# Output projection, first part: waits and instruction order between the turned attention copies into mixT and the hi/lo splits of the activations

A Trainium2 kernel in raw Bass, reviewed for correctness before it was run.

## The reference

~~~python
import math
import jax, jax.numpy as jnp
from jax import lax
import numpy as np
D_MODEL = 1024
BATCH = 1
SEQ = 1024
DEPTH = 1
HEAD_DIM = 64
POOL_WINDOWS = (2, 4, 8, 16)
POOL_GROUP_DIM = D_MODEL // 16
POOL_DIM = len(POOL_WINDOWS) * POOL_GROUP_DIM
ATTN_GROUPS = ((128, 1), (512, 4), (2048, 16))
N_ATTN_HEADS = (D_MODEL - POOL_DIM) // HEAD_DIM
HEADS_PER_GROUP = N_ATTN_HEADS // len(ATTN_GROUPS)
ATTN_DIM = N_ATTN_HEADS * HEAD_DIM
D_MIX = POOL_DIM + ATTN_DIM
D_IN = POOL_DIM + 3 * ATTN_DIM
D_FF = 64 * int(math.ceil(8 * D_MODEL / (3 * 64)))
RMS_EPS = 1e-6
kernel_name = "hymba_pool_dilated_alibi_macaron"
def alibi_slopes():
    s = np.array([2.0 ** (-8.0 * (i + 1) / N_ATTN_HEADS) for i in range(N_ATTN_HEADS)], np.float32)
    return jnp.asarray(s)
def rmsnorm(x, g):
    xf = x.astype(jnp.float32)
    y = xf * lax.rsqrt(jnp.mean(xf * xf, axis=-1, keepdims=True) + RMS_EPS)
    return (y * g.astype(jnp.float32)).astype(x.dtype)
def swiglu(h, w_gate, w_up, w_down):
    return (jax.nn.silu(h @ w_gate) * (h @ w_up)) @ w_down
def pool_mixer(u, w_lin, scale):
    B, S, _ = u.shape
    G = len(POOL_WINDOWS)
    uf = u.astype(jnp.float32).reshape(B, S, G, POOL_GROUP_DIM)
    csum = jnp.concatenate([jnp.zeros((B, 1, G, POOL_GROUP_DIM), jnp.float32),
                            jnp.cumsum(uf, axis=1)], axis=1)
    t = jnp.arange(S)
    outs = []
    for g, w in enumerate(POOL_WINDOWS):
        lo = jnp.clip(t - w // 2, 0, S)
        hi = jnp.clip(t - w // 2 + w, 0, S)
        cg = csum[:, :, g]
        win_sum = jnp.take(cg, hi, axis=1) - jnp.take(cg, lo, axis=1)
        mean = win_sum / (hi - lo).astype(jnp.float32)[None, :, None]
        outs.append(mean - uf[:, :, g])
    y = jnp.stack(outs, axis=2).astype(u.dtype)
    y = jnp.einsum('bsgc,gce->bsge', y, w_lin)
    return y.reshape(B, S, POOL_DIM) * scale
def dilated_window_attention(q, k, v, window, dilation, slopes):
    B, S, H, Dh = q.shape
    n_side = (window // 2) // dilation
    blk = n_side
    L = S // dilation
    nb = -(-L // blk)
    Lp = nb * blk
    def to_sub(a):
        return a.reshape(B, L, dilation, H, Dh).transpose(0, 2, 1, 3, 4).reshape(B * dilation, L, H, Dh)
    def windows(a):
        a = jnp.pad(to_sub(a), ((0, 0), (blk, Lp - L + blk), (0, 0), (0, 0)))
        a = a.reshape(-1, nb + 2, blk, H, Dh)
        return jnp.concatenate([a[:, :-2], a[:, 1:-1], a[:, 2:]], axis=2)
    qs = jnp.pad(to_sub(q), ((0, 0), (0, Lp - L), (0, 0), (0, 0))).reshape(-1, nb, blk, H, Dh)
    kw, vw = windows(k), windows(v)
    rel = jnp.arange(3 * blk)[None, :] - blk - jnp.arange(blk)[:, None]
    key_idx = (jnp.arange(nb)[:, None] - 1) * blk + jnp.arange(3 * blk)[None, :]
    valid = (jnp.abs(rel) <= n_side)[None] & ((key_idx >= 0) & (key_idx < L))[:, None, :]
    dist = (jnp.abs(rel) * dilation).astype(jnp.float32)
    bias = -slopes.astype(jnp.float32)[:, None, None] * dist[None]
    s = jnp.einsum('znqhd,znkhd->znhqk', qs, kw).astype(jnp.float32) * (Dh ** -0.5)
    s = jnp.where(valid[None, :, None], s + bias[None, None], -jnp.inf)
    m = jnp.max(s, axis=-1, keepdims=True)
    p = jnp.exp(s - m)
    den = jnp.sum(p, axis=-1)
    o = jnp.einsum('znhqk,znkhd->znqhd', p, vw.astype(jnp.float32))
    den_t = jnp.swapaxes(den, 2, 3)
    o = o / den_t[..., None]
    lse = jnp.swapaxes(m[..., 0], 2, 3) + jnp.log(den_t)
    def from_sub(a):
        a = a.reshape((B, dilation, Lp) + a.shape[3:])[:, :, :L]
        a = jnp.swapaxes(a, 1, 2)
        return a.reshape((B, S) + a.shape[3:])
    return from_sub(o), from_sub(lse)
def attention_mixer(q, k, v):
    B, S = q.shape[:2]
    slopes = alibi_slopes()
    outs, lses = [], []
    for gi, (window, dilation) in enumerate(ATTN_GROUPS):
        hs = slice(gi * HEADS_PER_GROUP, (gi + 1) * HEADS_PER_GROUP)
        o, lse = dilated_window_attention(q[:, :, hs], k[:, :, hs], v[:, :, hs],
                                          window, dilation, slopes[hs])
        outs.append(o)
        lses.append(lse)
    alpha = jax.nn.softmax(jnp.stack(lses, axis=0), axis=0)
    o = jnp.concatenate([outs[g] * alpha[g][..., None] for g in range(len(ATTN_GROUPS))], axis=2)
    return o.reshape(B, S, ATTN_DIM).astype(q.dtype)
def setup_inputs(seed: int = 0) -> dict:
    key = jax.random.key(seed)
    ks = jax.random.split(key, 20)
    f32 = jnp.float32
    def nrm(k, shape, fan_in):
        return jax.random.normal(k, shape, f32) * (fan_in ** -0.5)
    def gain(k, n):
        return 1.0 + 0.02 * jax.random.normal(k, (DEPTH, n), f32)
    return {
        "x": jax.random.normal(ks[0], (BATCH, SEQ, D_MODEL), f32),
        "g_ffn1_pre": gain(ks[1], D_MODEL),
        "w1_gate": nrm(ks[2], (DEPTH, D_MODEL, D_FF), D_MODEL),
        "w1_up": nrm(ks[3], (DEPTH, D_MODEL, D_FF), D_MODEL),
        "w1_down": nrm(ks[4], (DEPTH, D_FF, D_MODEL), D_FF),
        "g_ffn1_post": gain(ks[5], D_MODEL),
        "g_mix_pre": gain(ks[6], D_MODEL),
        "w_in": nrm(ks[7], (DEPTH, D_MODEL, D_IN), D_MODEL),
        "w_pool_lin": nrm(ks[8], (DEPTH, len(POOL_WINDOWS), POOL_GROUP_DIM, POOL_GROUP_DIM), POOL_GROUP_DIM),
        "pool_scale": gain(ks[9], POOL_DIM),
        "w_out": nrm(ks[10], (DEPTH, D_MIX, D_MODEL), D_MIX),
        "g_mix_post": gain(ks[11], D_MODEL),
        "g_ffn2_pre": gain(ks[12], D_MODEL),
        "w2_gate": nrm(ks[13], (DEPTH, D_MODEL, D_FF), D_MODEL),
        "w2_up": nrm(ks[14], (DEPTH, D_MODEL, D_FF), D_MODEL),
        "w2_down": nrm(ks[15], (DEPTH, D_FF, D_MODEL), D_FF),
        "g_ffn2_post": gain(ks[16], D_MODEL),
    }
def reference(x, g_ffn1_pre, w1_gate, w1_up, w1_down, g_ffn1_post, g_mix_pre, w_in,
              w_pool_lin, pool_scale, w_out, g_mix_post, g_ffn2_pre, w2_gate, w2_up,
              w2_down, g_ffn2_post):
    B, S, _ = x.shape
    for l in range(DEPTH):
        x = x + 0.5 * rmsnorm(swiglu(rmsnorm(x, g_ffn1_pre[l]), w1_gate[l], w1_up[l], w1_down[l]),
                              g_ffn1_post[l])
        h = rmsnorm(x, g_mix_pre[l])
        z = h @ w_in[l]
        u = z[..., :POOL_DIM]
        qkv = z[..., POOL_DIM:].reshape(B, S, 3, N_ATTN_HEADS, HEAD_DIM)
        a_pool = pool_mixer(u, w_pool_lin[l], pool_scale[l])
        a_attn = attention_mixer(qkv[:, :, 0], qkv[:, :, 1], qkv[:, :, 2])
        mix = jnp.concatenate([a_pool.astype(x.dtype), a_attn.astype(x.dtype)], axis=-1) @ w_out[l]
        x = x + rmsnorm(mix, g_mix_post[l])
        x = x + 0.5 * rmsnorm(swiglu(rmsnorm(x, g_ffn2_pre[l]), w2_gate[l], w2_up[l], w2_down[l]),
                              g_ffn2_post[l])
    return x
_drawn_inputs = setup_inputs
def setup_inputs(seed=0):
    import zlib
    import numpy as np
    out = dict(_drawn_inputs(seed))
    spreads = {}
    factors = {'g_ffn1_pre': 3.802,
     'g_ffn1_post': 5.631,
     'g_mix_pre': 3.698,
     'pool_scale': 12.003,
     'g_mix_post': 11.96,
     'g_ffn2_pre': 20.5,
     'g_ffn2_post': 36.563}
    for name, (base, spread) in spreads.items():
        noise = np.random.default_rng([zlib.crc32(name.encode()), seed]).standard_normal(out[name].shape)
        drawn = base * np.exp(spread * noise) if base else spread * noise
        out[name] = __import__('jax').numpy.asarray(drawn.astype(out[name].dtype))
    for name, factor in factors.items():
        out[name] = (out[name] * factor).astype(out[name].dtype)
    return out
~~~

## The kernel before

This version passed the check below.

Parts that the change does not touch are left out, as marked.

~~~python
from contextlib import ExitStack
import numpy as np
import concourse.bass as bass
from concourse import mybir
F32 = mybir.dt.float32
F32R = mybir.dt.float32r
ALU = mybir.AluOpType
ACT = mybir.ActivationFunctionType
AX = mybir.AxisListType
P = 128
SEQ, D = 1024, 1024
HALF = SEQ // 2
HT = HALF // P
NT = SEQ // P
DT = D // P
FF = 64 * -(-8 * D // (3 * 64))
HEAD = 64
NGROUP, HPG = 3, 4
POOL_DIM = D // 4
POOL_WINDOWS = (2, 4, 8, 16)
DILATION = (1, 4, 16)
N_HEADS = NGROUP * HPG
SIDE = 64
RMS_EPS = 1e-6
QK_SCALE = HEAD ** -0.5
MASKED = 1e30
NTILES = NGROUP * NT
PAD = max(POOL_WINDOWS) // 2
SLOPES = [float(np.float32(2.0 ** (-8.0 * (i + 1) / N_HEADS))) for i in range(N_HEADS)]
STAT_EXP = 7
POOL_STEPS = 1 + 2 * (2 + 4) + 4 * len(POOL_WINDOWS)
GP, PAIRS, PROD, HALF_D = 10, 11, 7, DT // 2
UNITS = 2 * GP
TAIL0 = 2 * P * GP
TAIL = FF - TAIL0 - P
X_T, Y_T, Z_T = range(3)
FIRST_G = [(X_T, 0), (Y_T, 0), (Z_T, 0)], [(Z_T, 1), (X_T, 1), (Y_T, 1)]
FIRST_M = [(0, 0), (1, 0), (0, 4), (1, 4), (0, 3), (1, 3), (0, 2), (1, 2), (0, 1), (1, 1), (0, 5), (1, 5), (0, 6), (1, 6)]
M_ORDER = FIRST_M + [(n, k) for n in range(2, UNITS) for k in range(PROD)]
M_STEPS = len(M_ORDER)
G_STEPS, D_STEPS = M_STEPS + 6, PAIRS * PROD
M_FRONT = 4
M_AT = {nk: m + 3 if m < M_FRONT else m + 6 for m, nk in enumerate(M_ORDER)}
TAIL_AT = {(X_T, 0): 0, (Y_T, 0): 1, (Z_T, 0): 2, (Z_T, 1): 7, (X_T, 1): 8, (Y_T, 1): 9}
TAIL_BANK = {(X_T, 0): 7, (Y_T, 0): 6, (Z_T, 0): 7, (Z_T, 1): 1, (X_T, 1): 5, (Y_T, 1): 1}
FIRST_STEPS = M_AT[2, 0]
G_BANK = (0, 1, 2, 3, 0, 1, 3)
OP_A11, OP_A12, OP_S2, OP_S3, OP_S1, OP_A22, OP_S4 = range(7)
OP_A21 = OP_S2
X_OP = (OP_A11, OP_S2, OP_S3, OP_S1, OP_A12, OP_A22, OP_S4)
T_AT = {1: 1, 2: 2, 3: 0, 5: 3}
T_USER = (3, 1, 2, 5)
T_LIST = [(0, 0), (0, 1), (1, 0), (0, 2), (1, 2), (0, 3), (1, 1), (1, 3)]\
    + [(n, t) for n in range(2, UNITS) for t in (0, 2, 1, 3)]
T_NO = {nt: i + 1 for i, nt in enumerate(T_LIST)}
POST_LIST = [(0, 1), (0, 2), (0, 3), (1, 1), (1, 2), (1, 3), (0, 4), (1, 4), (0, 5), (1, 5)]\
    + [(n, e) for n in range(2, UNITS) for e in range(1, 6)]
POST_NO = {ne: i + 1 for i, ne in enumerate(POST_LIST)}
POSTS = len(POST_LIST)
TURN2_AFTER = {0: 0, 1: 1, 3: 2, 4: 3}
TURN1_BANK, TURN2_BANK = (6, 0, 2, 4), (2, 0, 2, 6)
S_LIST = [(o, i) for o in (OP_S3, OP_S1, OP_S2, OP_S4) for i in range(HT)]
S_NO = {x: i + 1 for i, x in enumerate(S_LIST)}
N_S = len(S_LIST)
B11, B12, B21, B22 = range(4)
T_DOWN = [(B22,), (B21, "+", B22), (B21, "-", B11), (B12, "-", B22), (B21,), (B11,), (B12,)]
D_BANK = (4, 0, 0, 4, 0, 4, 0)
ON_TOP = (2, 6)
SUM_AT = [sum(1 for t in T_DOWN[:q] if len(t) == 3) for q in range(PROD + 1)]
D_SUMS = SUM_AT[-1] * PAIRS
AHEAD = {4: 0, 6: 1}
U_SUMS = [(0, "+", 1), (2, "+", 1), (2, "-", 0), (0, "+", 3), (3, "-", 1)]
H_OF = (7, 8, 1, 0, 4, 5, 6)
C11, C12, C21, C22 = range(4)
ACT_EVAC = [((C11, -1.0), (C12, 1.0)), ((C21, -1.0),), (), ((C22, 1.0),), (), (), ()]
DVE_EVAC = [(), (), ((C11, "+"), (C21, "+")), ((C12, "+"),), ((C11, "+"),), ((C21, "+"), (C22, "-")), ((C22, "+"),)]
W_GROUPS = [(0, 1), (1, 2), (2, 5), (5, 8), (8, 11)]
SQ1_AT, Z_AT, NEW_AT, SQ2_AT, NORM_AT = (0, 1, 2, 3), (2, 4, 6, 9), (3, 5, 7, 10), (4, 6, 8, 11), (6, 8, 10, 13)
TURN_AT, TURN_BANK, LO_AT, EVAC_AT = (14, 15, 17, 18), (4, 6, 4, 6), (15, 16, 18, 19), (11, 12, 12, 13)
RING, ST = 6, 6
RAW_SLOTS = 4
IN_UNITS = (POOL_DIM + 3 * N_HEADS * HEAD) // P
OUT_UNITS = DT
OUT_TILES = [(0, 1), (2, 3, 4), (5, 6, 7)]
# ... lines 85 to 88 left out
D_SLOT = (1, 2, 0)
_groups = [2 + 6 * a + 2 * g + e for g in range(NGROUP) for a in range(3) for e in range(2)]
IN_COLS = [_groups + [0, 1], [0, 1] + _groups]
Q_FFN, Q_MIX = (0, 16), 8
R_FFN, R_MIX = (0, 16), 8
OUT_SQ1, OUT_NEW, OUT_SQ2 = (7, 8, 16, 17, 19), (8, 9, 17, 18, 21), (9, 10, 18, 19, 22)
OUT_NORM, OUT_TURN = (10, 11, 19, 20), (12, 14, 20, 22)
EARLY = len(OUT_SQ1)
FILL, FILL_BANK = (6, 0, 8, 3, 14), (5, 5, 5, 5, 6)
STEPS = NTILES + 3
SCHEDULE = {
# ... lines 100 to 115 left out
AFTER_IN = [("outw", 1), ("nat", 0), ("v", 12), ("step", 19), ("v", 13), ("pool", 0), ("step", 20), ("v", 14), ("pool", 1),
            ("step", 21), ("xh", 0), ("v", 15), ("pool", 2), ("step", 22), ("xl", 0), ("pool", 3), ("stat", 23),
            ("step", 23), ("unit", 0), ("stat", 24), ("xh", 1), ("step", 24), ("nat", 1), ("step", 25), ("step", 26)]
SCORES_FIRST = 19
LAST_VALUES = 2
OUT_EARLY = OUT_UNITS - 1
V_NO, POOL_NO = (*range(12), 15, 16, 18, 20), (17, 19, 21, 22)
STAT_NO = {12: (1, 0), 13: (1, 1), 23: (2, 0), 24: (2, 1)}
TR_NAT, TR_ROWS, TR_COEF, TR_END = (14, 25), 26, 32, 43
TURNED_IN = {2: (30, 31), 3: (33, 34), 4: (35, 36), 5: (37, 38), 6: (39, 40), 7: (41, 42)}
TR_BANK = [4 + b % 4 for b in range(8)] + [7] * 7 + [5, 7] * 5 + [5] + [7, 4, 5, 6] + [7, 4, 5] + [6, 7, 4, 5] * 2 + [6, 7]
TR_ON_DVE = (1, 3, 5, 7, 9, 11, 14, 15, 20, 25, 31, 32, 34, 36, 38, 40, 42)
TR_ON_ACT = [b not in TR_ON_DVE for b in range(TR_END)]
# ... lines 129 to 146 left out
def layer_program(nc, io, out, xs1, xs2):
    hd = nc.dram_tensor("hd_dram", (PROD, PAIRS, P, HALF), F32).ap()
    ctx = ExitStack()
    with ctx:
        def sb(name, shape, dt=F32):
            return ctx.enter_context(nc.sbuf_tensor(name, shape, dt))
        def over(kb, name, shape, dt=F32):
            with ExitStack() as st:
                if kb:
                    st.enter_context(nc.sbuf_tensor("in_front_of_" + name, [P, 256 * kb], F32))
                return st.enter_context(nc.sbuf_tensor(name, shape, dt))
        def sem(name):
            return ctx.enter_context(nc.semaphore(name))
# ... lines 160 to 177 left out
        with ExitStack() as st:
            st.enter_context(nc.sbuf_tensor("in_front_of_wins", [P, 4 * D], F32))
            wins = [st.enter_context(nc.sbuf_tensor(f"win{n}", [P, PAD + SEQ], F32)) for n in (0, 1)]
# ... lines 181 to 215 left out
        with ExitStack() as st:
            st.enter_context(nc.sbuf_tensor("in_front_of_probsT", [P, 136 * 256 + 2 * (PAD + SEQ)], F32))
            probsT = st.enter_context(nc.sbuf_tensor("probsT", [P, 2, 2, HPG * P], F32))
# ... lines 219 to 224 left out
        ps = ctx.enter_context(nc.psum_tensor("ps", [P, 8, 512], F32))
# ... lines 226 to 384 left out
        def x_stored(eng, r):
            eng.wait_ge(x_out[r % 2], 16 * (r // 2 + 1))
        def tr_copied(eng, b):
            on_act = TR_ON_ACT[b]
            eng.wait_ge(tr_act if on_act else tr_dve, sum(1 for a in TR_ON_ACT[:b + 1] if a == on_act))
# ... lines 390 to 405 left out
        def copy_o(copy, l, c):
            g, w, b = (l - 2) // 2, l % 2, TURNED_IN[l][c]
            copy(b, natural(mixT[:, 2 + 2 * g + w, :], g, c), as_permuted(ps[:, TR_BANK[b], :], g))
        def scale_out(eng, g, w):
# ... lines 410 to 535 left out
        def _(act):
# ... lines 537 to 777 left out
                                x_load(R_FFN[p] + i + 2)
                            if p == 0:
                                sq2(Q_MIX + i, junk_d[:, :])
                        if p == 0 and e == TURN_AT[i]:
                            x_hi(Q_MIX + i, TURN_BANK[i])
                        if p == 1 and e == EVAC_AT[i] + 1:
                            act.wait_ge(y_dve, evac_count(DVE_EVAC, 1, 5, i, 0))
                            wait(act, sqa_done, i)
                            act.wait_ge(sq1_done, R_FFN[1] + HT)
                            act.activation(junk_d[:, 0:HALF], y_at(C21, i), ACT.Square, accum_out=ssa[:, i:i + 1])\
                               .then_inc(sqa_done, 1)
            def project_in(hf):
                u0 = IN_U0[hf]
                for l in range(IN_UNITS):
                    t, k = l // 4, l % 4
                    if hf == 1:
                        items(SCHEDULE.get((l, "mid"), []))
                    if l + 2 < IN_UNITS:
                        hi_proj(u0 + l + 2)
                    elif hf == 0:
                        hi_proj(u0 + l + 2)
                    if hf == 0 and t < HT:
                        if k == 0:
                            if t == 0:
                                act.wait_ge(xlo_done, Q_MIX + HT)
                                x_load(R_FFN[0] + HT)
                                x_load(R_FFN[0] + HT + 1)
                            sq1(R_FFN[0] + HT + t, junk_ps, half1(0))
                        if k == 1:
                            x_store(R_FFN[0] + HT + t)
                            if t + 2 < HT:
                                x_load(R_FFN[0] + HT + t + 2)
                            sq2(Q_MIX + HT + t, junk_ps)
                        if k == 2:
                            x_hi(Q_MIX + HT + t, 0)
                    act.wait_ge(used, u0 + l + 1)
                    src, scale = ps[:, 4 * (1 - hf) + l % 2, :], 1.0
                    col = IN_COLS[hf][l]
                    if col < 2:
                        if l == IN_UNITS - 2:
                            act.wait_ge(xT_done, Q_MIX + NT)
                            x_stored(act, NT - 2)
                            x_stored(act, NT - 1)
                        dst = u_pad[:, col, PAD + hf * HALF:PAD + (hf + 1) * HALF]
                    else:
                        g, a, e = (col - 2) // 2 % 3, (col - 2) // 6, col % 2
                        if a == 0:
                            scale = QK_SCALE
                        if hf == 0 and (g, a, e) == (2, 2, 0):
                            act.wait_ge(xn_done, Q_MIX + NT)
                        dst = (q_all, k_all, vT)[a][:, 2 * g + e, :]
                        dst, src = own_half(dst, src, g, hf)
                    act.activation(dst, src, ACT.Copy, scale=scale).then_inc(z_evac, 1)
                    if hf == 1:
                        items(SCHEDULE.get((l, "end"), []))
            def tr_copy(b, dst, src):
                act.wait_ge(tr_done, b + 1)
                act.activation(dst, src, ACT.Copy).then_inc(tr_act, 1)
            def exps(n):
                act.wait_ge(smax_done, n + 1)
                nk = P if n >= 2 * NT else 2 * P
                for h in range(HPG):
                    a = act.activation(probs[:, n % 2, h, 0:nk], probs[:, n % 2, h, 0:nk], ACT.Exp,
                                       bias=stats[:, n, 0, h:h + 1], accum_out=stats[:, n, 1, h:h + 1])
                a.then_inc(exp_done, 1)
            def items(todo):
                for what, n in todo:
                    if what == "step":
                        if 0 <= n - 2 < 2 * NT:
                            act.wait_ge(pT_done, n - 1)
                            act.activation(probsT[:, n % 2, 0, :], ps[:, 4, :], ACT.Copy).then_inc(pT_act, 1)
                        if n < NTILES:
                            exps(n)
                    elif what == "outw":
                        hi_proj(OUT_U0 + n)
                    elif what == "xh":
                        out_x_hi(n)
                    elif what == "pool":
                        tt, c, b = n // 2, n % 2, POOL_NO[n]
                        act.wait_ge(tr_done, b + 1)
                        act.activation(mixT[:, tt, c * HALF:(c + 1) * HALF], ps[:, TR_BANK[b], :], ACT.Copy,
                                       scale=pool_scale[:, tt:tt + 1]).then_inc(tr_act, 1)
                    elif what == "v" and TR_ON_ACT[V_NO[n]]:
                        copy_v(tr_copy, n)
                    elif what == "stat" and TR_ON_ACT[n]:
                        copy_stat(tr_copy, n)
            def copy_turned(l):
                for c, b in enumerate(TURNED_IN[l]):
                    if TR_ON_ACT[b]:
                        copy_o(tr_copy, l, c)
            def joint_softmax():
                act.wait_ge(stat_step, STAT_EXP)
                e = nat[:, 0, :, :].rearrange("p g n -> p (g n)")
                act.activation(e, e, ACT.Exp).then_inc(stat_exp, 1)
                for n in range(NTILES - LAST_VALUES, NTILES):
                    act.wait_ge(pv_done, n + 1)
                    act.activation(o_all[:, n, :], ps[:, 6, 0:HPG * HEAD], ACT.Copy).then_inc(o_done, 1)
                hi_proj(OUT_U0 + 2)
                for b in range(TR_ROWS, TR_ROWS + 4):
                    copy_coef_rows(tr_copy, b)
                copy_turned(2)
                out_x_hi(2)
                for l in range(3, OUT_UNITS):
                    hi_proj(OUT_U0 + l)
                    copy_turned(l)
                    if l < OUT_UNITS - 1:
                        out_x_hi(l)
            def out_x_hi(n):
                tiles = OUT_TILES[n // OUT_UNITS]
                if n < OUT_UNITS:
                    for b in POOL_NO[2 * n:2 * n + 2] if n < 2 else TURNED_IN[n]:
                        tr_copied(act, b)
                act.wait_ge(used, OUT_U0 + n - 2)
                x = mixT[:, n % OUT_UNITS, tiles[0] * P:(tiles[-1] + 1) * P]
                act.activation(hs_out[0][:, n % 3, 0:x.shape[-1]], x, ACT.Copy).then_inc(hi_done, 1)
            def out_hi(n):
                hi_proj(OUT_U0 + n)
                out_x_hi(n)
            def evac_mix(part):
                for b, i in enumerate(OUT_TILES[part]):
                    if b < len(OUT_TILES[part]) - 1:
                        act.wait_ge(mix_fin, sum(len(t) - 1 for t in OUT_TILES[:part]) + b + 1)
                    else:
                        act.wait_ge(used, OUT_U0 + OUT_UNITS * (part + 1))
                    act.activation(y_tile(i)[:, 0:HALF], ps[:, 2 * b, :], ACT.Copy).then_inc(mix_act, 1)
            def project_out():
                x_load(R_MIX)
                x_load(R_MIX + 1)
                for n in range(3 * OUT_UNITS - 1):
                    if n % OUT_UNITS == OUT_UNITS - 1:
                        evac_mix(n // OUT_UNITS)
                    if n + 2 == OUT_EARLY:
                        out_x_hi(n + 2)
                    elif OUT_EARLY < n + 2 < 3 * OUT_UNITS:
                        out_hi(n + 2)
                    for i in range(HT):
                        if n == OUT_TURN[i]:
                            x_hi(Q_FFN[1] + i, 6)
                            x_copy(Q_FFN[1] + i, 6)
                    for i in range(EARLY):
                        if n == OUT_SQ1[i]:
                            sq1(R_MIX + i, junk_f[:, :], mixed)
                        if n == OUT_SQ2[i]:
                            x_store(R_MIX + i)
                            x_load(R_MIX + i + 2)
                            sq2(Q_FFN[1] + i, junk_f[:, :])
                    if n >= 3 * OUT_UNITS - 3:
                        hi_tail(1, n - 3 * OUT_UNITS + 3)
            def last_mixed():
                evac_mix(2)
                for i in range(EARLY, NT):
                    sq1(R_MIX + i, junk_f[:, :], mixed)
                hi_tail(1, Z_T)
                for i in range(EARLY, NT - 1):
                    x_store(R_MIX + i)
                    if i + 2 < NT:
                        x_load(R_MIX + i + 2)
                    sq2(Q_FFN[1] + i, junk_f[:, :])
            def last_tiles():
                for i in range(HT):
                    act.wait_ge(y_dve, evac_count(DVE_EVAC, 1, PROD - 1, i, 0))
                    act.wait_ge(sq1_done, R_FFN[1] + HT + i)
                    act.activation(junk_d[:, HALF:D], y_at(C22, i), ACT.Square, accum_out=ss1[:, HT + i:HT + i + 1])\
                       .then_inc(sq1_done, 1)
            act.dma_start(g_pre_r[:, :], io["g_ffn1_pre"].to_broadcast([P, D])).then_inc(g0_in, 16)
            act.dma_start(ident[:, :], io["ident"]).then_inc(ident_in, 16)
            for i in range(HT):
                sq2(i, junk_0[:, i, :])
            for i in range(HT):
                if i == 2:
                    hi_tail(0, X_T)
                x_hi(i, TURN1_BANK[i])
                if i == 0:
                    x_copy(0, TURN1_BANK[0])
            hi_tail(0, Y_T)
            x_copy(1, TURN1_BANK[1], late=True)
            sq2(4, junk_0[:, 4, :])
            x_copy(2, TURN1_BANK[2], late=True)
            sq2(5, junk_0[:, 5, :])
            x_copy(3, TURN1_BANK[3], late=True)
            sq2(6, junk_0[:, 6, :])
            sq2(7, junk_0[:, 7, :])
            hi_tail(0, Z_T)
            gate_up(0)
            down(0)
            project_in(0)
            project_in(1)
            items(AFTER_IN)
            joint_softmax()
            project_out()
            last_mixed()
            gate_up(1)
            down(1)
            last_tiles()
        @block.vector
        def _(dve):
            def lo_tail(p, t):
                dve.wait_ge(hi_done, G0[p] + t + 1)
                dve.tensor_tensor(tail_w[t][:, 1, :], raw[:, t, :], tail_w[t][:, 0, :].bitcast(F32), ALU.subtract)\
                   .then_inc(lo_done, 1)
            def lo_g(p, m):
                n, k = M_ORDER[m]
                dve.wait_ge(hi_done, g_step(p, n, k))
                src = t_tile(n, T_AT[k]) if k in T_AT else w_block(n, {0: B11, 4: B21, 6: B22}[k])
                dve.tensor_tensor(small(m % RING, 1), src, small(m % RING, 0).bitcast(F32), ALU.subtract)\
                   .then_inc(lo_done, 4 if m == M_FRONT - 1 else 1)
            def lo_d(p, d):
                q, j = divmod(d, PAIRS)
                b = D_SLOT[d % 3]
                dve.wait_ge(hi_done, D0[p] + d + 1)
                src, hi, lo = st_op[:, d % ST, :], big(b, 0), big(b, 1)
                if len(T_DOWN[q]) == 3:
                    a = dve.tensor_tensor(lo, src, hi.bitcast(F32), ALU.subtract)
                else:
                    dve.tensor_tensor(lo[:, 0:HALF], src[:, 0:HALF], hi[:, 0:HALF].bitcast(F32), ALU.subtract)
                    a = dve.tensor_tensor(lo[:, HALF:D], wd_block(T_DOWN[q][0], j), hi[:, HALF:D].bitcast(F32),
                                          ALU.subtract)
                a.then_inc(lo_done, 1)
            def w_lo(u):
                k, b = u - IN_U0[0], out_slot(u)
                return dve.tensor_tensor(big(b, 1), raw[:, k % RAW_SLOTS, :], big(b, 0).bitcast(F32), ALU.subtract)
# ... lines 999 to 1251 left out
                            if k == 0:
                                scale_y(R_FFN[0] + HT + t, g_post_b)
                                x_new(R_FFN[0] + HT + t)
                            if k == 1:
                                x_norm(Q_MIX + HT + t, g_pre_b)
                            if k == 2:
                                x_lo(Q_MIX + HT + t, 0)
                else:
                    dve.wait_ge(const_in, 3 * 16)
                    for l in range(IN_UNITS):
                        items(SCHEDULE.get((l, "mid"), []))
                        if l + 2 < IN_UNITS:
                            lo_proj(u0 + l + 2)
                        items(SCHEDULE.get((l, "end"), []))
            def tr_copy(b, dst, src):
                dve.wait_ge(tr_done, b + 1)
                dve.tensor_copy(dst, src).then_inc(tr_dve, 1)
            def maxima(n):
                g, T = divmod(n, NT)
                nk = P if g == 2 else 2 * P
                d0 = {0: 0 if T == 0 else 2 if T == NT - 1 else 1, 1: T % 2 * 2, 2: 3}[g] * 2 * P
                dve.wait_ge(s_done, n + 1)
                for h in range(HPG):
                    a = dve.scalar_tensor_tensor(out=probs[:, n % 2, h, 0:nk], in0=distance[:, d0:d0 + nk],
                                                 scalar=-SLOPES[g * HPG + h] * DILATION[g],
                                                 in1=ps[:, s_banks(n) + h % 2, h // 2 * 256:h // 2 * 256 + nk],
                                                 op0=ALU.mult, op1=ALU.add)
                a.then_inc(biased, 1)
                dve.wait_ge(biased, n + 1)
                dve.tensor_reduce(stats[:, n, 0, :], probs[:, n % 2, :, 0:nk], AX.X, ALU.max,
                                  negate=True).then_inc(smax_done, 1)
            def copy_values(n):
                dve.wait_ge(pv_done, n + 1)
                dve.tensor_copy(o_all[:, n, :], ps[:, 6, 0:HPG * HEAD]).then_inc(o_done, 1)
            def items(todo):
                for what, n in todo:
                    if what == "step":
                        if 0 <= n - 2 < NTILES:
                            dve.wait_ge(pT_done, n - 1)
                            c = 1 if n - 2 < 2 * NT else 0
                            dve.tensor_copy(probsT[:, n % 2, c, :], ps[:, 4 + c, :]).then_inc(pT_dve, 1)
                        if SCORES_FIRST <= n < NTILES:
                            maxima(n)
                        if 0 <= n - 3 < NTILES - LAST_VALUES:
                            copy_values(n - 3)
                        if n < SCORES_FIRST:
                            maxima(n)
                    elif what == "outw":
                        out_w_lo(n)
                    elif what == "xl":
                        out_x_lo(n)
                    elif what == "nat":
                        (first_stats, last_stats)[n]()
                    elif what == "v" and not TR_ON_ACT[V_NO[n]]:
                        copy_v(tr_copy, n)
                    elif what == "stat" and not TR_ON_ACT[n]:
                        copy_stat(tr_copy, n)
            def copy_turned(l):
                for c, b in enumerate(TURNED_IN[l]):
                    if not TR_ON_ACT[b]:
                        copy_o(tr_copy, l, c)
            steps = [0]
            def step(ins):
                steps[0] += 1
                ins.then_inc(stat_step, 1)
            def all_steps():
                dve.wait_ge(stat_step, steps[0])
            def each(ap):
                return ap.rearrange("p (o n) -> p o n", o=1).to_broadcast([P, NGROUP, NT * HPG])
            def stats_back(k):
                b = TR_NAT[k]
                dve.wait_ge(tr_done, b + 1)
                back = ps[:, TR_BANK[b], 0:2 * NT * HPG].rearrange("p (j s h) -> p s j h", s=2, h=HPG)
                for s in (0, 1):
                    a = dve.tensor_copy(nat[:, s, k + 1, :].rearrange("p (j h) -> p j h", h=HPG), back[:, s, :, :])
                    step(a) if s == 0 else a.then_inc(tr_dve, 1)
            def first_stats():
                dve.wait_ge(smax_done, NT)
                dve.wait_ge(exp_done, NT)
                for s in (0, 1):
                    step(dve.tensor_copy(nat[:, s, 0, :].rearrange("p (j h) -> p j h", h=HPG), stats[:, 0:NT, s, :]))
                stats_back(0)
                all_steps()
                step(dve.tensor_tensor(m_all[:, :], nat[:, 0, 0, :], nat[:, 0, 1, :], ALU.min))
            def last_stats():
                stats_back(1)
                all_steps()
                step(dve.tensor_tensor(m_all[:, :], m_all[:, :], nat[:, 0, 2, :], ALU.min))
                all_steps()
                step(dve.tensor_tensor(nat[:, 0, :, :], each(m_all[:, :]), nat[:, 0, :, :], ALU.subtract))
                assert steps[0] == STAT_EXP
            def joint_softmax():
                dve.wait_ge(stat_exp, 1)
                tr_copied(dve, TR_NAT[1])
                step(dve.tensor_tensor(nat[:, 1, :, :], nat[:, 1, :, :], nat[:, 0, :, :], ALU.mult))
                all_steps()
                step(dve.tensor_tensor(den_sum[:, :], nat[:, 1, 0, :], nat[:, 1, 1, :], ALU.add))
                all_steps()
                step(dve.tensor_tensor(den_sum[:, :], den_sum[:, :], nat[:, 1, 2, :], ALU.add))
                all_steps()
                step(dve.reciprocal(m_all[:, :], den_sum[:, :]))
                all_steps()
                dve.tensor_tensor(nat[:, 0, :, :], nat[:, 0, :, :], each(m_all[:, :]), ALU.mult).then_inc(coef_done, 1)
                dve.wait_ge(coef_done, 1)
                dve.tensor_copy(coef[:, 0:NT * HPG], nat[:, 0, 0, :]).then_inc(coef_done, 1)
                dve.wait_ge(coef_done, 2)
                scale_out(dve, 0, 0).then_inc(scaled, 1)
                out_x_lo(1)
                scale_out(dve, 0, 1).then_inc(scaled, 1)
                out_w_lo(2)
                copy_turned(2)
                out_x_lo(2)
                tr_copy(TR_COEF, coef[:, NT * HPG:], ps[:, TR_BANK[TR_COEF], 0:2 * NT * HPG])
                for l in range(3, OUT_UNITS):
                    out_w_lo(l)
                    copy_turned(l)
                    if l < OUT_UNITS - 1:
                        out_x_lo(l)
            def out_w_lo(n):
                dve.wait_ge(w_hi_done, n + 1)
                w_lo(OUT_U0 + n)
            def out_x_lo(n):
                tiles = OUT_TILES[n // OUT_UNITS]
                x = mixT[:, n % OUT_UNITS, tiles[0] * P:(tiles[-1] + 1) * P]
                c = x.shape[-1]
                dve.wait_ge(hi_done, OUT_U0 + n + 1)
                dve.tensor_tensor(hs_out[1][:, n % 3, 0:c], x, hs_out[0][:, n % 3, 0:c].bitcast(F32), ALU.subtract)\
                   .then_inc(lo_done, 1)
            def out_lo(n):
                out_w_lo(n)
                out_x_lo(n)
            def evac_mix(part):
                for b, i in enumerate(OUT_TILES[part]):
                    if b < len(OUT_TILES[part]) - 1:
                        dve.wait_ge(mix_fin, sum(len(t) - 1 for t in OUT_TILES[:part]) + b + 1)
                    else:
                        dve.wait_ge(used, OUT_U0 + OUT_UNITS * (part + 1))
                    dve.tensor_copy(y_tile(i)[:, HALF:D], ps[:, 2 * b + 1, :]).then_inc(mix_dve, 1)
            def project_out():
                dve.wait_ge(g_in, 64)
                for n in range(3 * OUT_UNITS - 1):
                    if n % OUT_UNITS == OUT_UNITS - 1:
                        evac_mix(n // OUT_UNITS)
                    if n + 2 == OUT_EARLY:
                        out_x_lo(n + 2)
                    elif OUT_EARLY < n + 2 < 3 * OUT_UNITS:
                        out_lo(n + 2)
                    for i in range(EARLY):
                        if n == OUT_NEW[i]:
                            scale_y(R_MIX + i, g_post_r)
                            x_new(R_MIX + i)
                        if i < HT and n == OUT_NORM[i]:
                            x_norm(Q_FFN[1] + i, g_pre_r)
                    for i in range(HT):
                        if n == OUT_TURN[i]:
                            x_lo(Q_FFN[1] + i, 6, copied=True)
                lo_tail(1, X_T)
            def last_mixed():
                lo_tail(1, Y_T)
                x_norm(Q_FFN[1] + EARLY - 1, g_pre_r)
                evac_mix(2)
                scale_y(R_MIX + 5, g_post_r)
                x_new(R_MIX + 5)
                scale_y(R_MIX + 6, g_post_r)
                x_new(R_MIX + 6)
                lo_tail(1, Z_T)
                scale_y(R_MIX + 7, g_post_r)
                x_norm(Q_FFN[1] + 5, g_pre_r)
                x_new(R_MIX + 7)
                x_norm(Q_FFN[1] + 6, g_pre_r)
                x_norm(Q_FFN[1] + 7, g_pre_r)
            def last_tiles():
                dve.wait_ge(x_last_in, 16)
                def finish(i):
                    y = y1[:, i, :]
                    dve.wait_ge(za_done, HT)
                    dve.wait_ge(zb_done, i + 1)
                    dve.wait_ge(r1_done, R_FFN[1] + HT + i + 1)
                    dve.scalar_tensor_tensor(out=y, in0=y, scalar=r1[:, HT + i:HT + i + 1], in1=x_last[:, i, :],
                                             op0=ALU.mult, op1=ALU.add).then_inc(last_dve, 1)
                for i in range(HT):
                    evac(1, PROD - 1, i)
                    if i:
                        finish(i - 1)
                    y = y_at(C22, i)
                    dve.wait_ge(sq1_done, R_FFN[1] + HT + i + 1)
                    dve.tensor_tensor(y, y, g_post_b[:, HALF:D], ALU.mult).then_inc(zb_done, 1)
                finish(HT - 1)
            dve.wait_ge(g0_in, 16)
            for i in range(HT):
                x_norm(i, g_pre_r)
            x_lo(0, TURN1_BANK[0], copied=True)
            x_lo(1, TURN1_BANK[1])
            lo_tail(0, X_T)
            x_lo(2, TURN1_BANK[2])
            x_lo(3, TURN1_BANK[3])
            lo_tail(0, Y_T)
            x_norm(4, g_pre_r)
            x_norm(5, g_pre_r)
            lo_tail(0, Z_T)
            x_norm(6, g_pre_r)
            x_norm(7, g_pre_r)
            gate_up(0)
            down(0)
            project_in(0)
            project_in(1)
            items(AFTER_IN)
            joint_softmax()
            project_out()
            last_mixed()
            gate_up(1)
            down(1)
            last_tiles()
        @block.gpsimd
        def _(pool):
            pool.memset(neg_half[:, :], -0.5).then_inc(zeroed, 1)
            pool.wait_ge(zeroed, 1)
            def rstd(ss, ms, r, i, ms_done, n, half):
                f = 4.0 if half else 1.0
                c = slice(i, i + 1)
                pool.tensor_scalar(ms[:, c], ss[:, c], f / D, f * RMS_EPS, ALU.mult, ALU.add).then_inc(ms_done, 1)
                pool.wait_ge(ms_done, n + 1)
                return pool.tensor_tensor(r[:, c], ms[:, c], neg_half[:, :], ALU.pow)
            def scale_of_y(r):
                pool.wait_ge(sq1_done, r + 1)
                rstd(ss1, ms1, r1, r % NT, ms1_done, r, not R_MIX <= r < R_FFN[1]).then_inc(r1_done, 1)
            def scale_x(q):
                pool.wait_ge(sq2_done, q + 1)
                rstd(ss2, ms2, r2, q % NT, ms2_done, q, False).then_inc(r2_done, 1)
# ... lines 1481 to 1569 left out
            def pooling():
# ... lines 1571 to 1576 left out
                END = PAD + SEQ
# ... lines 1578 to 1622 left out
            pool.wait_ge(scaled, 2)
            tr_copied(pool, TR_COEF)
            for g in (1, 2):
                for w in (0, 1):
# ... lines 1627 to 1652 left out
        def _(pe):
# ... lines 1654 to 1865 left out
            def tr_bank(b):
                before = [a for a in range(b) if TR_BANK[a] == TR_BANK[b]]
                if before:
                    tr_copied(pe, before[-1])
                return TR_BANK[b]
            def turn_v(v):
# ... lines 1872 to 1921 left out
            def turn(n):
# ... lines 1923 to 1927 left out
                if n == 1:
                    tr_copied(pe, 4)
                    tr_copied(pe, 5)
                for c in range(len(vs)):
                    for h in range(HPG):
# ... lines 1933 to 1935 left out
            def values(n):
# ... lines 1937 to 1939 left out
                v = (7, 11, 12 + n % NT // 2)[n // NT]
                tr_copied(pe, V_NO[v])
                if n < 2 * NT:
                    tr_copied(pe, V_NO[v - 1])
                if n >= 1:
                    pe.wait_ge(o_done, n)
# ... lines 1946 to 1981 left out
            def pool_linear(t):
                pe.wait_ge(pool_step, POOL_STEPS)
                pe.wait_ge(w_pool_in, 16 * len(POOL_WINDOWS))
                tt, c, b = t // 2, t % 2, POOL_NO[t]
                bank = tr_bank(b)
                pe.matmul(ps[:, bank, :], sel_w[:, tt, :], u_pad[:, tt, PAD + c * HALF:PAD + (c + 1) * HALF],
                          start=True, stop=True).then_inc(tr_done, 1)
            def turn_back(k):
                b = TR_NAT[k]
                for a, (g, _) in STAT_NO.items():
                    if g == k + 1:
                        tr_copied(pe, a)
                bank = tr_bank(b)
                for j in range(NT):
# ... lines 1996 to 2010 left out
            def turn_coefficients_back():
                for b in range(TR_ROWS, TR_ROWS + 4):
                    tr_copied(pe, b)
                bank = tr_bank(TR_COEF)
                for g in range(2):
# ... lines 2016 to 2020 left out
            def turn_outputs(l):
                g, w = (l - 2) // 2, l % 2
                pe.wait_ge(scaled, l - 1)
                for c, b in enumerate(TURNED_IN[l]):
                    bank = tr_bank(b)
                    for T in range(4):
# ... lines 2027 to 2095 left out
def kernel(**inputs):
# ... lines 2097 to 2108 left out
    io = {n: nc.dram_tensor(f"in_{n}_dram", a.shape, F32, kind="ExternalInput").ap() for n, a in arrays.items()}
    out = nc.dram_tensor("out_dram", (SEQ, D), F32, kind="ExternalOutput").ap()
    xs1 = nc.dram_tensor("xs1_dram", (SEQ, D), F32).ap()
    xs2 = nc.dram_tensor("xs2_dram", (SEQ, D), F32).ap()
# ... lines 2113 to 2116 left out
~~~

## The change

The first part of the output projection multiplies only token tiles 0 and 1, so its activation slices need only columns 0:256 of each `mixT` unit. The change lets ScalarE start its hi split once the first of a unit's two bank copies has landed. VectorE does its lo split before its own second-half copy. The full wait on both copies moves to unit `OUT_UNITS`, where the second part starts reading later tokens. The aim is to take the second copy off the path to the first matmuls.

~~~diff
--- before.py
+++ after.py
@@ -884,9 +884,11 @@
                         out_x_hi(l)
             def out_x_hi(n):
                 tiles = OUT_TILES[n // OUT_UNITS]
                 if n < OUT_UNITS:
-                    for b in POOL_NO[2 * n:2 * n + 2] if n < 2 else TURNED_IN[n]:
+                    tr_copied(act, POOL_NO[2 * n] if n < 2 else TURNED_IN[n][0])
+                elif n == OUT_UNITS:
+                    for b in TURNED_IN[OUT_UNITS - 1]:
                         tr_copied(act, b)
                 act.wait_ge(used, OUT_U0 + n - 2)
                 x = mixT[:, n % OUT_UNITS, tiles[0] * P:(tiles[-1] + 1) * P]
                 act.activation(hs_out[0][:, n % 3, 0:x.shape[-1]], x, ACT.Copy).then_inc(hi_done, 1)
@@ -1358,16 +1360,16 @@
                 scale_out(dve, 0, 0).then_inc(scaled, 1)
                 out_x_lo(1)
                 scale_out(dve, 0, 1).then_inc(scaled, 1)
                 out_w_lo(2)
+                out_x_lo(2)
                 copy_turned(2)
-                out_x_lo(2)
                 tr_copy(TR_COEF, coef[:, NT * HPG:], ps[:, TR_BANK[TR_COEF], 0:2 * NT * HPG])
                 for l in range(3, OUT_UNITS):
                     out_w_lo(l)
-                    copy_turned(l)
                     if l < OUT_UNITS - 1:
                         out_x_lo(l)
+                    copy_turned(l)
             def out_w_lo(n):
                 dve.wait_ge(w_hi_done, n + 1)
                 w_lo(OUT_U0 + n)
             def out_x_lo(n):
~~~

## The check

The check is the build for the chip, then a run in the instruction-level simulator with its race detector on. The run must end, and the outputs must be finite and agree with the reference within bounds. The ways it can end:

A. it passes
B. a data race: two accesses to the same memory (SBUF, PSUM or DRAM) that nothing orders, a PSUM bank conflict among them
C. a semaphore race: a wait that different increments can meet, or an increment or clear that is not ordered with a wait and can change what the wait sees
D. deadlock or hang: instructions wait on each other for ever, whether the build finds the cycle, the simulator stops, or the run times out
E. NaN or inf turns up in an output or on the way
F. wrong values: finite, but they differ from the reference by more than the check allows
G. a read of memory that was never written or still holds another tile's data, or an access out of bounds
H. the build refuses the kernel: no space, an operand or instruction that the hardware rules do not allow, or a check of the builder such as low-precision accumulation
I. the chip stops the program with an error

## The review, before the run

**What moved.** For `n < 8`, `out_x_hi(n)` now waits for one bank: `POOL_NO[2 * n]` or `TURNED_IN[n][0]`. In every pair of `TURNED_IN` the first bank (30, 33, 35, 37, 39, 41) is copied by ACT. The second (31, 34, 36, 38, 40, 42) is in `TR_ON_DVE`. ACT therefore waits only for its own copy. DVE runs `out_x_lo(l)` ahead of its half of `copy_turned(l)` for l = 2..6.

**Does half c = 0 cover columns 0:256?**
- Pool units 0 and 1: yes. The destination is `mixT[:, tt, c * HALF:(c + 1) * HALF]`, and both copies are on ACT.
- Units 2 and 3 (g = 0, dilation 1): yes. Half 0 is tokens 0..511.
- Units 4 to 7 (dilations 4 and 16): doubtful. The destination is `natural(mixT[...], g, c)`, whose body is not shown, so the layout must be inferred.
  - `maxima` uses `T % 2 * 2` for g = 1, so two consecutive tiles form one residue: the order is residue-major.
  - For g = 2 a residue has 64 positions, so one tile holds two residues spread over all 1024 tokens.
  - `turn_outputs` turns four tiles per bank.
  - `("stat", 23)`, which is (2, 0), precedes `("step", 23)`. Half 0 of group 2 therefore cannot need tile 23, so halves are runs of four permuted tiles.
  - Half 0 is then residues 0–1 of 4, or 0–7 of 16. Half 1 fills the other residues. Of columns 0:256, 128 come from the second copy.

**Units 4, 5, 6.** ACT reads `mixT[:, n, 0:256]` and raises `hi_done`. DVE waits for that in `out_x_lo`, and only afterwards copies half 1. ACT's read is thus ordered before the DVE write, on the wrong side. Half the columns hold whatever was there before, and the products are wrong. SBUF is heavily overlaid here, so those bytes were probably written earlier and are finite. On DVE itself, the lo read is followed by an overlapping write with no wait on the read.

**Unit 7.** `out_x_lo(7)` is not in the loop. DVE does `out_w_lo(7)`, then copy 42, then `out_x_lo(7)` in `project_out`. ACT's `out_x_hi(7)` waits for `tr_act` ≥ 26 (bank 41) and `used` ≥ `OUT_U0 + 5`.
- Copy 42 raises `tr_dve` to 17, which ACT first waits for at n = 8.
- `used` ≥ `OUT_U0 + 5` means units 0–4 are consumed. That needs DVE's lo work for unit 4, not copy 42.
- Copy 42 itself waits only for `tr_done` ≥ 43, not for ACT's read.

So ACT's read of columns 0:256 and DVE's strided write of residues 8–15 into the same columns have no order. The old loop over both entries of `TURNED_IN[n]` supplied it. This is the place to trust least.

**Parts 2 and 3.** At n = 8 ACT waits for banks 41 and 42. Both counters run in copy order, so that covers every earlier copy, the second pool halves included. DVE follows through `hi_done`. Safe.

**Counts.** No increment is added or removed. `hi_done`, `lo_done`, `tr_act` and `tr_dve` keep their totals and their per-engine order. No semaphore race seen.

**Deadlock.** `out_x_lo(l)` needs unit l−3 consumed, and DVE's copy now follows it.
- Bank 38 reuses bank 34's slot, bank 40 reuses 36's and bank 42 reuses 38's.
- PE must therefore finish unit 0 before `turn_outputs(5)`, unit 1 before `turn_outputs(6)` and unit 2 before `turn_outputs(7)`.
- Unit 0 runs in `AFTER_IN`. The rest fits any ordinary interleaving, though the PE order is not shown.

**PSUM.** `tr_bank` still waits for the previous copy of the same bank. No new conflict. Shapes, dtypes and allocations are unchanged.

**Which failure shows first.** The stale reads of units 4–6 would give wrong values at the final comparison. The unordered pair on unit 7 is visible to the race detector during the run, earlier than that.

Chances: A 8%, B 57%, C 1%, D 4%, E 4%, F 19%, G 6%, H 0.5%, I 0.5%.

Forecast: B.

## The result

The version read memory that it had not written, or went out of bounds.

~~~text
RuntimeError: Attempt to read data for sbuf tensor mixT (id: 108) accessed memory that's potentially conflicting with
  - q_all (line 157, 
~~~

## The repair

A later version passed the same check. Against the failing version:

~~~diff
--- before.py
+++ after.py
@@ -879,21 +879,20 @@
                 out_x_hi(2)
                 for l in range(3, OUT_UNITS):
                     hi_proj(OUT_U0 + l)
                     copy_turned(l)
                     if l < OUT_UNITS - 1:
                         out_x_hi(l)
             def out_x_hi(n):
                 tiles = OUT_TILES[n // OUT_UNITS]
                 if n < OUT_UNITS:
-                    tr_copied(act, POOL_NO[2 * n] if n < 2 else TURNED_IN[n][0])
-                elif n == OUT_UNITS:
-                    for b in TURNED_IN[OUT_UNITS - 1]:
+                    turned = POOL_NO[2 * n:2 * n + 2] if n < 2 else TURNED_IN[n]
+                    for b in turned[:1] if n < 4 else turned:
                         tr_copied(act, b)
                 act.wait_ge(used, OUT_U0 + n - 2)
                 x = mixT[:, n % OUT_UNITS, tiles[0] * P:(tiles[-1] + 1) * P]
                 act.activation(hs_out[0][:, n % 3, 0:x.shape[-1]], x, ACT.Copy).then_inc(hi_done, 1)
             def out_hi(n):
                 hi_proj(OUT_U0 + n)
                 out_x_hi(n)
             def evac_mix(part):
                 for b, i in enumerate(OUT_TILES[part]):
@@ -1355,26 +1354,26 @@
                 all_steps()
                 dve.tensor_tensor(nat[:, 0, :, :], nat[:, 0, :, :], each(m_all[:, :]), ALU.mult).then_inc(coef_done, 1)
                 dve.wait_ge(coef_done, 1)
                 dve.tensor_copy(coef[:, 0:NT * HPG], nat[:, 0, 0, :]).then_inc(coef_done, 1)
                 dve.wait_ge(coef_done, 2)
                 scale_out(dve, 0, 0).then_inc(scaled, 1)
                 out_x_lo(1)
                 scale_out(dve, 0, 1).then_inc(scaled, 1)
                 out_w_lo(2)
+                copy_turned(2)
                 out_x_lo(2)
-                copy_turned(2)
                 tr_copy(TR_COEF, coef[:, NT * HPG:], ps[:, TR_BANK[TR_COEF], 0:2 * NT * HPG])
                 for l in range(3, OUT_UNITS):
+                    copy_turned(l)
                     out_w_lo(l)
                     if l < OUT_UNITS - 1:
                         out_x_lo(l)
-                    copy_turned(l)
             def out_w_lo(n):
                 dve.wait_ge(w_hi_done, n + 1)
                 w_lo(OUT_U0 + n)
             def out_x_lo(n):
                 tiles = OUT_TILES[n // OUT_UNITS]
                 x = mixT[:, n % OUT_UNITS, tiles[0] * P:(tiles[-1] + 1) * P]
                 c = x.shape[-1]
                 dve.wait_ge(hi_done, OUT_U0 + n + 1)
                 dve.tensor_tensor(hs_out[1][:, n % 3, 0:c], x, hs_out[0][:, n % 3, 0:c].bitcast(F32), ALU.subtract)\
~~~

## Which parts matter

Each of these was run through the same check:

- only the part of the repair at lines 888 to 890 (from `tr_copied(act, POOL_NO[2 * n] if n < 2 else TURNED_IN[n][0])`) of the failing version: deadlocked ("DeadlockException: Deadlock detected! / simulate(): machine quiescent with 51 timeline(s) still parked — deadlock: /   core 0 I-14118: parked on DeviceAcquire { device: Engine { engine: PE, component: WAIT_STAGE }, role: OTHER, parts: DeviceParts { mask: 65535, mode: 0 } }")
- only the part of the repair at lines 1364 to 1368 (from `out_x_lo(2)`) of the failing version: read memory that it had not written, or went out of bounds, as before
- only the part of the repair at lines 1371 to 1371 (from `copy_turned(l)`) of the failing version: read memory that it had not written, or went out of bounds, as before
- the repair without its part at lines 888 to 890 (from `tr_copied(act, POOL_NO[2 * n] if n < 2 else TURNED_IN[n][0])`) of the failing version: read memory that it had not written, or went out of bounds, as before
- the repair without its part at lines 1364 to 1368 (from `out_x_lo(2)`) of the failing version: deadlocked ("DeadlockException: Deadlock detected! / simulate(): machine quiescent with 55 timeline(s) still parked — deadlock: /   core 0 I-14103: parked on DeviceAcquire { device: Engine { engine: PE, component: WAIT_STAGE }, role: OTHER, parts: DeviceParts { mask: 65535, mode: 0 } }")
- the repair without its part at lines 1371 to 1371 (from `copy_turned(l)`) of the failing version: read memory that it had not written, or went out of bounds, as before

## Why

**The fault.** The failing `out_x_hi(n)` waits for one bank only: `tr_copied(act, POOL_NO[2 * n] if n < 2 else TURNED_IN[n][0])`. For units 2 to 7 the first bank of the pair is copied by ScalarE and the second by VectorE (31, 34, 36, 38, 40 and 42 are in `TR_ON_DVE`). ScalarE thus waits only for its own copy. It then reads `mixT[:, n, 0:256]`, since the first entry of `OUT_TILES` is `(0, 1)`.

One bank holds four turned tiles. Group 0 has dilation 1, so the first bank of units 2 and 3 covers tokens 0 to 511 and therefore columns 0:256. Units 4 to 7 have dilation 4 and 16. There `copy_o` writes through `natural(...)`, whose body is left out. If tiles run residue by residue, half 0 holds residues 0–1 of 4, or 0–7 of 16. Of columns 0:256 it fills 128; the other 128 come from the second bank. The repair's boundary `n < 4` agrees with this.

**The order of events.** In `joint_softmax`, at l = 4, ScalarE copies bank 35 and runs `out_x_hi(4)`. VectorE at l = 4 runs `out_x_lo(4)` first, which waits for that `hi_done`, and only then copies bank 36. The read is thus forced ahead of the write. `mixT` lies over bytes that belonged to `q_all`, and the simulator refused to read those bytes through `mixT`.

The message is cut off and names neither engine nor unit. Unit 4 follows by elimination: the passing version keeps the one-bank wait for units 0 to 3. ScalarE's read comes first there, because VectorE's waits for it.

**What the runs decide.**
- Restoring VectorE's order without the ScalarE wait still gave the bad read. The missing second wait is therefore a fault by itself.
- The wait alone deadlocked. In code order VectorE at l = 4 reaches `out_x_lo(4)` before `copy_turned(4)`. ScalarE's `out_x_hi(4)` waits for `tr_dve` ≥ 14, which bank 36 raises. ScalarE waits for a copy that VectorE has queued behind a wait on ScalarE. For l = 4 to 6 the VectorE order must be restored too; at l = 7 the loop has no `out_x_lo`. The tool text shows only a parked PE timeline, so this cycle is read from the code.
- Lines 1364–1368 and 1371 are two ends of one move, so a part alone is no clean test. Without 1364–1368, no `copy_turned(l)` remains for l ≥ 3. `tr_dve` stops at 12 and ScalarE waits for ever.
- Without 1371, each copy from l = 3 on runs twice. The second copy of bank 34 raises `tr_dve` to 14, so the wait for bank 36 can pass early. The bad read came back, which fits this count.

**Why it is a cure.** In the repaired version units 4 to 7 wait for both banks, and VectorE copies before it waits for `hi_done`. The read is then ordered after both writes. Dropping the `elif n == OUT_UNITS` wait is safe: unit 7 already waits for banks 41 and 42, the last of each counter.

**Not settled.** No run shows whether moving `copy_turned(2)`, or the units 2 and 3 order, was needed. From the printed code it does not look needed, since only columns from half 0 are read there; most of the PE order is left out. Placing `copy_turned(l)` ahead of `out_w_lo(l)` also looks unnecessary, because the version before the change passed with the opposite order (keeping that order with the new wait: not run).

## On a chip

It would do harm on a chip: for units 4 to 6 the code forces the read ahead of the second copy, so half of the activation columns would be stale bytes and the products wrong, with nothing shown that would report it. For unit 7 the outcome would depend on timing. This rests on the code, and on the Trainium skill's "Trainium Architecture — The Big Picture", which says engines run in parallel and synchronise only through semaphores.

## The review in hindsight

The review named the cause: one bank covers only 128 of columns 0:256 in the dilated units, and units 4, 5 and 6 are read before VectorE's copy. It then chose B where the result is G.

The step that went wrong is "SBUF is heavily overlaid here, so those bytes were probably written earlier and are finite", followed by "The stale reads of units 4–6 would give wrong values at the final comparison". It took finite bytes to be readable bytes. The overlay it had noticed pointed the other way: bytes last owned by another tensor are refused when read through `mixT`, at the read itself and not at the comparison.

The order of trips was in the printed code as well. `out_x_hi(4)` runs inside `for l in range(3, OUT_UNITS)` of `joint_softmax`, while `out_x_hi(7)`, the pair it forecast as the first failure, is issued only in `project_out`. Unit 4 had to stop the run first. The counts, the semaphore check and the part 2 and 3 argument were sound.

## What to carry to other kernels

When a wait is narrowed because a reader needs only part of a buffer, map the writer's layout onto the columns read for every group: a permuted or strided copy can fill only half of a contiguous slice. Where buffers are overlaid, a read ahead of the write can touch another tensor's bytes, and for a read like ScalarE's activation here the simulator then stops at the first such read that the run reaches, not at the final comparison. A wait and the position of the copy that satisfies it must be checked together: restoring the wait alone deadlocked here. Repeating a copy also raises its counter early and can let a later wait pass.
